# A change to a kernel

A Trainium2 kernel in Tile. Each change is traced through the code before it is run; then its result is given, and at the end why.

## The inputs

From the reference program:

~~~python
D_MODEL = 1024
BATCH = 1
SEQ = 256
DEPTH = 2
MEM_LEN = 256
POOL_WIDTH = 512
POOL_GROUPS = 4
POOL_WINDOWS = (2, 4, 8, 16)
POOL_GROUP_DIM = POOL_WIDTH // POOL_GROUPS
SGU_WIDTH = 512
SGU_GROUPS = 4
SGU_GROUP_DIM = SGU_WIDTH // SGU_GROUPS
CHUNK = 128
IN_COLS = POOL_WIDTH + 2 * SGU_WIDTH + 2 * D_MODEL
XATTN_HEADS = 4
XATTN_HEAD_DIM = D_MODEL // XATTN_HEADS
D_FF = 2816
N_EXPERTS = 8
TOP_K = 2
D_FF_EXPERT = 3584
N_DENSE = (DEPTH + 1) // 2
N_MOE = DEPTH // 2
EPS = 1e-6
kernel_name = "hybrid_pool_sgu_xattn_moe_trunk"
_drawn_inputs = setup_inputs
def setup_inputs(seed: int = 0) -> dict:
    key = jax.random.key(seed)
    ks = jax.random.split(key, 32)
    f32 = jnp.float32
    def nrm(k, shape, scale):
        return jax.random.normal(k, shape, f32) * scale
    def gain(k, shape):
        return 1.0 + 0.02 * jax.random.normal(k, shape, f32)
    return {
        "x": nrm(ks[0], (BATCH, SEQ, D_MODEL), 1.0),
        "mem": nrm(ks[1], (BATCH, MEM_LEN, D_MODEL), 1.0),
        "norm_mem": gain(ks[2], (D_MODEL,)),
        "norm_mix": gain(ks[3], (DEPTH, D_MODEL)),
        "w_in": nrm(ks[4], (DEPTH, D_MODEL, IN_COLS), D_MODEL ** -0.5),
        "pool_mix": nrm(ks[5], (DEPTH, POOL_GROUPS, POOL_GROUP_DIM, POOL_GROUP_DIM), POOL_GROUP_DIM ** -0.5),
        "pool_scale": 1.0 + 0.1 * jax.random.normal(ks[6], (DEPTH, POOL_WIDTH), f32),
        "sgu_ln_g": gain(ks[7], (DEPTH, SGU_WIDTH)),
        "sgu_ln_b": nrm(ks[8], (DEPTH, SGU_WIDTH), 0.02),
        "w_spatial": nrm(ks[9], (DEPTH, SGU_GROUPS, CHUNK, CHUNK), CHUNK ** -0.5),
        "b_spatial": 1.0 + 0.1 * jax.random.normal(ks[10], (DEPTH, SGU_GROUPS, CHUNK), f32),
        "w_branch_a": nrm(ks[11], (DEPTH, POOL_WIDTH, D_MODEL), POOL_WIDTH ** -0.5),
        "w_branch_b": nrm(ks[12], (DEPTH, SGU_WIDTH, D_MODEL), SGU_WIDTH ** -0.5),
        "w_out": nrm(ks[13], (DEPTH, D_MODEL, D_MODEL), D_MODEL ** -0.5),
        "norm_xattn": gain(ks[14], (DEPTH, D_MODEL)),
        "w_xq": nrm(ks[15], (DEPTH, D_MODEL, D_MODEL), D_MODEL ** -0.5),
        "w_xkv": nrm(ks[16], (DEPTH, D_MODEL, 2 * D_MODEL), D_MODEL ** -0.5),
        "w_xo": nrm(ks[17], (DEPTH, D_MODEL, D_MODEL), D_MODEL ** -0.5),
        "norm_ffn": gain(ks[18], (DEPTH, D_MODEL)),
        "w_ff_gu": nrm(ks[19], (N_DENSE, D_MODEL, 2 * D_FF), D_MODEL ** -0.5),
        "w_ff_down": nrm(ks[20], (N_DENSE, D_FF, D_MODEL), D_FF ** -0.5),
        "w_router": nrm(ks[21], (N_MOE, D_MODEL, N_EXPERTS), D_MODEL ** -0.5),
        "w_moe_gu": nrm(ks[22], (N_MOE, N_EXPERTS, D_MODEL, 2 * D_FF_EXPERT), D_MODEL ** -0.5),
        "w_moe_down": nrm(ks[23], (N_MOE, N_EXPERTS, D_FF_EXPERT, D_MODEL), D_FF_EXPERT ** -0.5),
        "norm_final": gain(ks[24], (D_MODEL,)),
    }
def setup_inputs(seed=0):
    import zlib
    import numpy as np
    out = dict(_drawn_inputs(seed))
    spreads = {}
    factors = {'norm_mem': 4.905,
     'sgu_ln_g': 4.553,
     'sgu_ln_b': 4.648,
     'norm_xattn': 8.0,
     'norm_final': 8.166,
     'norm_ffn': 2.996}
    for name, (base, spread) in spreads.items():
        noise = np.random.default_rng([zlib.crc32(name.encode()), seed]).standard_normal(out[name].shape)
        drawn = base * np.exp(spread * noise) if base else spread * noise
        out[name] = __import__('jax').numpy.asarray(drawn.astype(out[name].dtype))
    for name, factor in factors.items():
        out[name] = (out[name] * factor).astype(out[name].dtype)
    return out
~~~

## The kernel

This version passes the check below. Parts that the changes do not touch are left out, as marked.

~~~python
from contextlib import ExitStack
import numpy as np
import concourse.bass as bass
import concourse.tile as tile
from concourse import mybir
from concourse.bass import ds
from concourse._compat import with_exitstack
F32 = mybir.dt.float32
F32R = mybir.dt.float32r
I32 = mybir.dt.int32
U32 = mybir.dt.uint32
AF = mybir.ActivationFunctionType
ALU = mybir.AluOpType
AX = mybir.AxisListType
PSUM = bass.MemoryType.PSUM
D = 1024
T = 256
NT = 2
KB = 8
DEPTH = 2
HEADS = 4
D_FF = 2816
NE = 8
D_FE = 3584
EPS = 1e-6
WINDOWS = (2, 4, 8, 16)
BIG = 4096.0
NJ = D_FF // 256
EJ = D_FE // 512
EC = 6 * EJ
C_BAND = 0
C_FIRST = C_BAND + 512
C_OFF = C_FIRST + 512
C_END = C_OFF + 64
K_PART = 128
K_RANK = 129
K_LESS = 137
K_END = 145
S_WSP = 0
S_MIX = 512
S_END = 1024
S_LN = S_END
V_SCALE = 0
V_BSP = 4
V_END = 8
BACC = {"dynamic_dma_scratch_size": 1024}
LOOK_FIRST = 3
LOOK = 2
LOOK_PHASE = 2
SPARE = {15: "r8", 17: "w4"}
WEIGHT_BUFS = {"raw": 15, "whi": 4, "wlo": 4}
ACT_BUFS = {"w4": 2, "w2": 9, "r8": 4, "sel": 2}
SPLIT = ((0, 0), (0, 1), (1, 0))
RANK = (-1, 4, 0, 1, 5, 2, 6, 3)
NARROW = (1, 4, 6)
FEW = 4
LAST = ((0, 0, (0, 1)), (0, 1, (0, 1)), (1, 0, (0, 1)), (1, 1, (0,)), (1, 1, (1,)))
def nothing():
    pass
class Trunk:
    def __init__(self, ctx, tc, a, out):
        self.tc, self.nc, self.a, self.out = tc, tc.nc, a, out
        ep = ctx.enter_context
        self.cp = ep(tc.tile_pool(name="const", bufs=1))
        self.wp = Slots(ep(tc.tile_pool(name="weights", bufs=1)), WEIGHT_BUFS)
        self.ap = Slots(ep(tc.tile_pool(name="act", bufs=1)), ACT_BUFS)
        self.sp = ep(tc.tile_pool(name="small", bufs=4))
        self.pp = ep(tc.tile_pool(name="psum", bufs=8, space=PSUM))
        self.cst = self.cp.tile([128, K_END], F32, name="cst")
        self.x = [self.cp.tile([128, D], F32, name=f"x{t}") for t in range(NT)]
        self.pending = []
        self.fetched = None
        self.nhalf = self.cp.tile([128, NT], F32, name="nhalf")
        head = self.cp.tile([128, 128 + KB], F32, name="head")
        self.head, self.ident, self.mem_g = head, head[:, :128], head[:, 128:]
        self.scl = self.cp.tile([128, DEPTH * V_END], F32, name="scl")
        mem_r = self.cp.tile([128, NT], F32, name="mem_r")
        self.mem_r = [mem_r[:, t:t + 1] for t in range(NT)]
    def bank(self):
        return self.pp.tile([128, 512], F32, name="bank", tag="bank")
    def small(self, n, dt=F32):
        return self.sp.tile([128, n], dt, name=f"small{n}", tag=f"small{n}{dt}")
    def fetch(self, src, tag="raw"):
        if tag == "w4":
            raw = [self.ap.tile([128, 1024], F32, name="raw", tag=tag) for _ in range(2)]
            for h in range(2):
                self.fetched = self.nc.sync.dma_start(raw[h], src[:, h * 1024:(h + 1) * 1024])
            return raw
        raw = (self.wp if tag == "raw" else self.ap).tile([128, 2048], F32, name="raw", tag=tag)
        self.fetched = self.nc.sync.dma_start(raw, src)
        return [raw[:, :1024], raw[:, 1024:]]
    def half(self, r, pool=False):
        hi = self.wp.tile([128, 2, 512], F32R, name="whi")
        lo = self.wp.tile([128, 2, 512], F32R, name="wlo")
        h2 = hi.rearrange("p a b -> p (a b)")
        i = self.nc.scalar.activation(h2, r, AF.Copy)
        engine = self.nc.gpsimd if pool else self.nc.vector
        j = engine.tensor_tensor(lo.rearrange("p a b -> p (a b)"), r, h2.bitcast(F32), op=ALU.subtract)
        self.halved = i, j
        return hi, lo
    def weights(self, src):
        raw = self.fetch(src)
        return [self.half(raw[0]), self.half(raw[1])]
    def products(self, terms, first, last, late=None):
        mm = self.nc.tensor.matmul
        seen = set()
        for ps, a, w in terms:
            for v in a:
                mm(ps, v, w[0], start=first and id(ps) not in seen, stop=False)
                seen.add(id(ps))
        def low():
            left = [id(ps) for ps, _, _ in terms]
            for ps, a, w in terms:
                left.remove(id(ps))
                mm(ps, a[0], w[1], start=False, stop=last and id(ps) not in left)
        if late is None:
            low()
# ... lines 118 to 121 left out
    def split(self, hi, lo, src, engine=None):
        self.nc.scalar.activation(hi, src, AF.Copy)
        (engine or self.nc.vector).tensor_tensor(lo, src, hi.bitcast(F32), op=ALU.subtract)
    def accumulate(self, ps, lhs, halves, k0=0, first=True, last=True):
        for j, (hi, lo) in enumerate(halves):
            self.products([(ps, lhs(k0 + 2 * j + i), (hi[:, i], lo[:, i])) for i in range(2)],
                          first and j == 0, last and j == len(halves) - 1)
            if j == min(1, len(halves) - 1):
                self.flush()
        return ps
    def block(self, lhs, w, i, nchunk, ahead=None):
        stream = ahead or Stream(self, [w[c] for c in range(i * nchunk, (i + 1) * nchunk)])
        def one(t):
            return self.accumulate(self.bank(), lhs[t], stream.take(2 * nchunk))
        return [lambda: one(0), lambda: one(1)]
    def rstd(self, ms, r=None, n=1):
        v = self.small(n)
        self.nc.gpsimd.tensor_scalar_add(v, ms, EPS)
        r = self.small(n) if r is None else r
        self.nc.gpsimd.tensor_tensor(r, v, self.nhalf[:, :n], op=ALU.pow)
        return r
    def gain(self, row, g=None):
        g = self.wp.tile([128, 2048], F32, name="gain", tag="raw")[:, :D] if g is None else g
        with self.tc.issue_after(self.fetched.ins) if self.fetched else ExitStack():
            self.nc.sync.dma_start(g, bass.AP(tensor=row.tensor, offset=row.offset, ap=[[0, 128], [1, D]]))
        return g
    def rms(self, pool, x, g):
        nc = self.nc
        hn = pool.tile([128, D], F32, name="hn", tag="w4")
        ms = self.small(1)
        nc.scalar.activation(hn, x, AF.Square, scale=1.0 / 32.0, accum_out=ms)
        r = self.rstd(ms)
        nc.vector.scalar_tensor_tensor(hn, x, r, g, op0=ALU.mult, op1=ALU.mult)
        return hn
    def new_t(self, pool, tag="r8"):
        v = pool.tile([128, 2, KB, 128], F32R, name="tsplit", tag=tag)
        return v[:, 0], v[:, 1]
    def transpose_half(self, src, q, dst, scale=None):
        ps = self.bank()
        for i in range(4):
            k = 4 * q + i
            self.nc.tensor.transpose(ps[:, i * 128:(i + 1) * 128], src[:, k * 128:(k + 1) * 128], self.ident)
        h = dst[0][:, 4 * q:4 * q + 4].rearrange("p a b -> p (a b)")
        l = dst[1][:, 4 * q:4 * q + 4].rearrange("p a b -> p (a b)")
        if scale is None:
            self.split(h, l, ps)
        else:
            self.nc.scalar.activation(h, ps, AF.Copy, scale=scale)
            self.nc.vector.scalar_tensor_tensor(l, ps, scale, h.bitcast(F32), op0=ALU.mult, op1=ALU.subtract)
    def transposed(self, pool, src, tag="r8"):
        dst = self.new_t(pool, tag)
        for q in range(2):
            self.transpose_half(src, q, dst)
        return self.by_block(*dst)
    @staticmethod
    def by_block(hi, lo):
        return lambda k: (hi[:, k], lo[:, k])
    @staticmethod
    def by_cols(hi, lo, t):
        return lambda k: (hi[:, k, t * 128:(t + 1) * 128], lo[:, k, t * 128:(t + 1) * 128])
    def residual(self, ps, t, n):
        xs = self.x[t][:, n * 512:(n + 1) * 512]
        self.nc.vector.tensor_tensor(xs, xs, ps, op=ALU.add)
    def mixer_params(self, l):
        nc, a, P = self.nc, self.a, self.ap
        prm = self.wp.tile([128, 2048], F32, name="prm", tag="raw")
        nc.sync.dma_start(prm[:, :S_END], a["prm"][l])
        row = a["ln"][l]
        nc.sync.dma_start(prm[:, S_END:],
                          bass.AP(tensor=row.tensor, offset=row.offset, ap=[[0, 128], [1, 1024]]))
        wsp = P.tile([128, 4, 128], F32, name="wsp", tag="w2")
        nc.gpsimd.affine_select(wsp, prm[:, S_WSP:S_WSP + 512].rearrange("p (g t) -> p g t", g=4),
                                pattern=[[0, 4], [1, 128]], compare_op=ALU.is_ge, fill=0.0,
                                base=0, channel_multiplier=-1)
        return prm, wsp
    def mixer(self, l, h, m, ahead):
        nc, a, P = self.nc, self.a, self.ap
        w = a["w_in"][l]
        def act(ps, func, name, scale=1.0):
            s = P.tile([128, 512], F32, name=name, tag="w2")
            nc.scalar.activation(s, ps, func, scale=scale)
            return s
# ... lines 204 to 208 left out
        c = self.wp.tile([128, 2048], F32, name="bands", tag="raw")
# ... lines 210 to 226 left out
        asp = P.tile([128, 2, 4, T], F32R, name="asp", tag="r8")
# ... lines 228 to 270 left out
        last = self.block(h, w, 6, 2)
        gb.append([act(last[0](), AF.Tanh, "gate", 0.5)])
        ssp = P.tile([128, 2, 4, T], F32R, name="ssp", tag="r8")
# ... lines 274 to 283 left out
        def turn(t, q):
            if q == 0:
                mt.append(self.new_t(P))
            self.transpose_half(m[t], q, mt[t], 0.5)
# ... lines 288 to 305 left out
        def out(t, kh, ns=(0, 1), parts=(0, 1)):
            for n in ns:
                if (kh, n) not in halves:
                    halves[kh, n] = self.weights(w[2 * kh + n])
                if kh == 0:
                    ys[t, n] = self.bank()
                for i in parts:
                    self.accumulate(ys[t, n], lhs(t), halves[kh, n][i:i + 1], 4 * kh + 2 * i,
                                    kh == i == 0, kh == i == 1)
                if kh == 1 and 1 in parts:
                    self.residual(ys[t, n], t, n)
        return out
    def to_fp32_transposed(self, ps, dst, scale):
        s = self.ap.tile([128, 512], F32, name="td", tag="w2")
        self.nc.scalar.activation(s, ps, AF.Copy, scale=scale)
        def turn():
            pt = self.bank()
            for i in range(4):
                self.nc.tensor.transpose(pt[:, i * 128:(i + 1) * 128], s[:, i * 128:(i + 1) * 128], self.ident)
            self.split(*dst, pt.rearrange("p (a b) -> p a b", a=4))
        self.pending.append(turn)
    def flush(self):
        todo, self.pending = self.pending, []
        for f in todo:
            f()
    def keys(self, l, n, ahead=None, first=None):
        def one(t, f, then):
            ps = f() if first is None or t else first
            then()
            if (n, t) == (0, 0):
                self.kt = [self.wp.tile([128, KB, 256], F32R, name="kt", tag="raw") for _ in range(2)]
            self.to_fp32_transposed(ps, [k[:, 4 * n:4 * n + 4, t * 128:(t + 1) * 128] for k in self.kt], self.mem_r[t])
        fs = self.block(self.mem_t, self.a["w_xkv"][l], n, 2, ahead)
        return [lambda then=nothing: one(0, fs[0], then), lambda then=nothing: one(1, fs[1], then)]
    def values(self, l, n):
        def one(t, f, then):
            ps = f()
            then()
            if (n, t) == (0, 0):
                self.v = [self.wp.tile([128, NT, D], F32R, name="v", tag="raw") for _ in range(2)]
            hi, lo = [v[:, t, n * 512:(n + 1) * 512] for v in self.v]
            self.nc.scalar.activation(hi, ps, AF.Copy, scale=self.mem_r[t])
            self.nc.vector.scalar_tensor_tensor(lo, ps, self.mem_r[t], hi.bitcast(F32), op0=ALU.mult, op1=ALU.subtract)
        fs = self.block(self.mem_t, self.a["w_xkv"][l], 2 + n, 2)
        return [lambda then=nothing: one(0, fs[0], then), lambda then=nothing: one(1, fs[1], then)]
    def attend(self, q, hp, prs):
        nc, P = self.nc, self.ap
        s = P.tile([128, 512], F32, name="td", tag="w2")
# ... lines 354 to 358 left out
        qt = [P.tile([128, 4, 128], F32R, name="qt", tag="w2") for _ in range(2)]
# ... lines 360 to 372 left out
        pr = P.tile([128, 512], F32, name="pr", tag="w2")
# ... lines 374 to 384 left out
    def mix_values(self, hp, prs, ot):
        nc, P = self.nc, self.ap
        prt = []
        for i in range(2):
# ... lines 389 to 393 left out
            prt.append([P.tile([128, 2, T], F32R, name="prt", tag="w2") for _ in range(2)])
# ... lines 395 to 407 left out
    def attention(self, l, h, fill, ahead, rest=False):
        a, P = self.a, self.ap
        fill = list(fill)
        ot, ch, prs = [], {}, [[], []]
        def start(hp, t, f):
            ps = f()
            ch[hp, t] = self.attend(ps, hp, prs[hp])
            next(ch[hp, t])
        def step(*which):
            for c in which:
                next(ch[c])
        def filler():
            if fill:
                fill.pop(0)()
        q0 = self.block(h, a["w_xq"][l], 0, 2, ahead)
        q1 = self.block(h, a["w_xq"][l], 1, 2)
        out = self.out_proj(lambda t: self.by_cols(*ot, t), a["w_xo"][l])
        start(0, 0, q0[0])
        start(0, 1, q0[1])
        step((0, 0))
        start(1, 0, q1[0])
        step((0, 0), (0, 1))
        start(1, 1, q1[1])
        step((0, 1), (1, 0))
        ot += [P.tile([128, KB, T], F32R, name="ot", tag="r8") for _ in range(2)]
        mix = [self.mix_values(hp, prs[hp], ot) for hp in range(2)]
        filler()
        next(mix[0])
        step((1, 0), (1, 1))
        filler()
        while len(fill) > 1:
            filler()
        next(mix[0])
        step((1, 1))
        filler()
        out(0, 0)
        next(mix[1])
        out(1, 0)
        next(mix[1])
        if not rest:
            for n in range(2):
                out(0, 1, (n,))
                out(1, 1, (n,))
            return
        out(0, 1)
        return lambda *which: out(1, 1, *which)
    def gate(self, pool, g, u, n):
        s = pool.tile([128, n * 128], F32, name="sg", tag="w2")
        self.nc.scalar.activation(s, g, AF.Silu)
        self.nc.vector.tensor_tensor(s, s, u, op=ALU.mult)
        return s
    def turn(self, pool, s, n):
        ps = self.bank()
        for i in range(n):
            self.nc.tensor.transpose(ps[:, i * 128:(i + 1) * 128], s[:, i * 128:(i + 1) * 128], self.ident)
        hi = pool.tile([128, n, 128], F32R, name="hghi", tag="w2")
        lo = pool.tile([128, n, 128], F32R, name="hglo", tag="w2")
        self.split(hi.rearrange("p a b -> p (a b)"), lo.rearrange("p a b -> p (a b)"), ps[:, :n * 128])
        return hi, lo
    def dense_ffn(self, l, h, ahead):
        a, P = self.a, self.ap
        y = [[self.bank() for _ in range(2)] for _ in range(NT)]
        def down(j, hg):
            halves = self.weights(a["w_ff_down"][l // 2][j])
            for t in range(NT):
                for i, (hi, lo) in enumerate(halves):
                    self.products([(y[t][n], (hg[t][0][:, i], hg[t][1][:, i]), (hi[:, n], lo[:, n])) for n in range(2)],
                                  j == 0 and i == 0, j == NJ - 1 and i == 1)
                if j == NJ - 1:
                    for n in range(2):
                        self.residual(y[t][n], t, n)
# ... lines 479 to 490 left out
    def moe(self, l, last):
        nc, tc, a, P = self.nc, self.tc, self.a, self.ap
# ... lines 493 to 495 left out
        wg = P.tile([128, KB * NE + KB], F32, name="wr", tag="w2")
# ... lines 497 to 500 left out
        tri = P.tile([128, 2, 128], F32R, name="tri", tag="w2")
# ... lines 502 to 504 left out
        xs = [P.tile([128, D], F32, name="xs", tag="w4") for _ in range(NT)]
        g = self.gain(a["norm_ffn"][l], xs[1])
        htd = [P.tile([128, 2, D], F32R, name="htd", tag="r8") for _ in range(NT)]
        rs = P.tile([128, NT], F32, name="rs")
        rs = [rs[:, t:t + 1] for t in range(NT)]
        ms = [self.small(1) for _ in range(NT)]
        route = P.tile([128, NT, 4 * NE], F32, name="route", tag="w2")
        mx = [route[:, t, :NE] for t in range(NT)]
        ix = [P.tile([128, NE], U32, name=f"ix{t}") for t in range(NT)]
        fx = [route[:, t, NE:NE + 2] for t in range(NT)]
        oh = [route[:, t, 2 * NE:].rearrange("p (a e) -> p a e", a=2) for t in range(NT)]
        mask = [P.tile([128, NE], F32R, name=f"mask{t}") for t in range(NT)]
        table, placed = [P.tile([128, 6, NE], F32, name=n) for n in ("table", "placed")]
        pos, comb = [table[:, t] for t in range(NT)], [table[:, NT + t] for t in range(NT)]
        count = P.tile([128, 1 + NE], I32, name="count")
        base = table[:, 2 * NT + 1]
        shift = P.tile([128, 128], F32R, name="shift")
        nc.vector.tensor_scalar(shift, iota, self.cst[:, K_PART:K_PART + 1], -64.0, op0=ALU.subtract, op1=ALU.is_equal)
        hts = P.tile([128, NT, KB, 128], F32, name="ht", tag="r8")
        def scaled(t, n):
            cs = slice(n * 512, (n + 1) * 512)
            nc.vector.tensor_tensor(xs[t][:, cs], self.x[t][:, cs], g[:, cs], op=ALU.mult)
        def factor(t):
            nc.scalar.activation(htd[t][:, 0], self.x[t], AF.Square, scale=1.0 / 32.0, accum_out=ms[t])
            self.rstd(ms[t], rs[t])
        def high(t):
            nc.scalar.activation(htd[t][:, 0], xs[t], AF.Copy, scale=rs[t])
        def low(t, cs=slice(0, D)):
            nc.vector.scalar_tensor_tensor(htd[t][:, 1, cs], xs[t][:, cs], rs[t], htd[t][:, 0, cs].bitcast(F32),
                                           op0=ALU.mult, op1=ALU.subtract)
        def flip(t, q, scalar):
            ps = self.bank()
            for i in range(4):
                k = 4 * q + i
                nc.tensor.transpose(ps[:, i * 128:(i + 1) * 128], self.x[t][:, k * 128:(k + 1) * 128], self.ident)
            hq = hts[:, t, 4 * q:4 * q + 4].rearrange("p a b -> p (a b)")
            if scalar:
                nc.scalar.activation(hq, ps, AF.Copy)
            else:
                nc.vector.tensor_copy(hq, ps)
        def logits(t, ps, q):
            for k in range(4 * q, 4 * q + 4):
                nc.tensor.matmul(ps[:, :8 * NE], hts[:, t, k], wr[:, k, None, :].to_broadcast([128, 8, NE]),
                                 start=k == 0, stop=k == KB - 1)
        def top(t, ps):
            nc.vector.max(mx[t], ps[:, :NE])
            nc.vector.max_index(ix[t], mx[t], ps[:, :NE])
            nc.vector.tensor_copy(fx[t], ix[t][:, 0:2])
            nc.vector.tensor_tensor(oh[t], iota[:, None, :NE].to_broadcast([128, 2, NE]),
                                    fx[t][:, :, None].to_broadcast([128, 2, NE]), op=ALU.is_equal)
            nc.vector.tensor_tensor(mask[t], oh[t][:, 0], oh[t][:, 1], op=ALU.add)
            nc.vector.tensor_scalar(pos[t], mask[t].bitcast(F32), -BIG, BIG, op0=ALU.mult, op1=ALU.add)
        def place(t, ps):
            nc.vector.tensor_tensor(pos[t], pos[t], ps[:, :NE], op=ALU.add)
        def choose(pcol, places=(0,)):
            s = P.tile([128, len(places), 128], F32R, name="sel")
            for i, p in enumerate(places):
                if p in NARROW:
                    nc.vector.tensor_scalar(s[:, i].rearrange("p (a b) -> p a b", a=2),
                                            iota[:, None, :64].to_broadcast([128, 2, 64]), pcol[:, i:i + 1], None,
                                            op0=ALU.is_equal)
                else:
                    nc.vector.tensor_scalar(s[:, i], iota, pcol[:, i:i + 1], None, op0=ALU.is_equal)
            return s
        def spans(places):
            if places[0] in NARROW:
                return [slice(0, 64), slice(64, 192)], slice(64, 256)
            ends = [128 * i + (64 if p in NARROW else 128) for i, p in enumerate(places)]
            return [slice(128 * i, e) for i, e in enumerate(ends)], slice(0, ends[-1])
        def collect(ps, ks, t, v, sel, places=(0,)):
            w = 512 // len(ks)
            cols = spans(places)[1]
            moving = sel.rearrange("p n s -> p (n s)")[:, cols]
            for i, k in enumerate(ks):
                nc.tensor.matmul(ps[:, i * w:i * w + cols.stop - cols.start], htd[t][:, v, k * 128:(k + 1) * 128],
                                 moving, start=t == 0 and i == 0, stop=t == NT - 1 and i == len(ks) - 1)
        def gathered(ps, ks, v, xg, places=(0,)):
            p = ps.rearrange("p (k c) -> p k c", k=len(ks))
            for x, cols in zip(xg, spans(places)[0]):
                dst = x[v][:, ks[0]:ks[-1] + 1] if len(x) == 2 else x[0][:, ks[0]:ks[-1] + 1, 64 * v:64 * v + 64]
                if v == 0:
                    nc.scalar.activation(dst, p[:, :, cols], AF.Copy)
                else:
                    nc.vector.tensor_copy(dst, p[:, :, cols])
        def slot_tiles(places):
            res = []
            for p in places:
                if p in NARROW:
                    res.append([P.tile([128, KB, 128], F32R, name="xg", tag="w4")])
                else:
                    x = P.tile([128, 2, KB, 128], F32R, name="xg", tag="r8")
                    res.append([x[:, v] for v in range(2)])
            return res
        def slots(sel, n):
            ps = self.bank()
            for e in range(n):
                for t in range(NT):
                    o = (NT * e + t) * 128
                    nc.tensor.transpose(ps[:, o:o + 128], sel[t][:, e].bitcast(F32), self.ident)
            st = P.tile([128, n, T], F32R, name="selt", tag="w2")
            nc.vector.tensor_copy(st, ps[:, :n * T].rearrange("p (n t) -> p n t", n=n))
            return [st[:, e] for e in range(n)]
        def prepare(places, res):
            p0 = places[0]
            sel = [choose(placed[:, t, p0:p0 + len(places)], places) for t in range(NT)]
            yield
            yield
            xg = slot_tiles(places)
            yield from gather(sel, xg, places)
            res += zip(xg, [[st] for st in slots(sel, len(places))])
        def gather(sel, xg, places=(0,)):
            n = len(xg)
            for k in range(0, KB, 4 // n):
                ks = list(range(k, k + 4 // n))
                for v in range(2):
                    ps = self.bank()
                    for t in range(NT):
                        collect(ps, ks, t, v, sel[t], places)
                    gathered(ps, ks, v, xg, places)
                    yield
        def up(src, j, xg):
            g = self.accumulate(self.bank(), xg, self.weights(src(6 * j)) + self.weights(src(6 * j + 1)))
            u = self.accumulate(self.bank(), xg, self.weights(src(6 * j + 2)) + self.weights(src(6 * j + 3)))
            return self.gate(P, g, u, 4)
        def down(src, j, hg, y):
            halves = self.weights(src(6 * j + 4)) + self.weights(src(6 * j + 5))
            for i, (hi, lo) in enumerate(halves):
                self.products([(y[n], (hg[0][:, i], hg[1][:, i]), (hi[:, n], lo[:, n])) for n in range(2)],
                              j == 0 and i == 0, j == EJ - 1 and i == 3)
        def scatter(y, st, ccol, n, whole=False):
            ys = []
            if whole:
                st = st.bitcast(F32)
            def parts():
                for _ in range(1 if whole else 2):
                    ys.append(P.tile([128, 512], F32 if whole else F32R, name="ysplit", tag="w2"))
                if whole:
                    nc.scalar.activation(ys[0], y[n], AF.Copy)
                else:
                    self.split(ys[0], ys[1], y[n])
            def add(t):
                ps = self.bank()
                for v in range(len(ys)):
                    nc.tensor.matmul(ps, st[:, t * 128:(t + 1) * 128], ys[v], start=v == 0, stop=v == len(ys) - 1)
                x = self.x[t][:, n * 512:(n + 1) * 512]
                nc.vector.scalar_tensor_tensor(x, ps, ccol[t], x, op0=ALU.mult, op1=ALU.add)
            return [parts] + [lambda t=t: add(t) for t in range(NT)]
        def scatter_all(y, st, ccol):
            fs = [scatter(y, st, ccol, n) for n in range(2)]
            for i in range(1 + NT):
                for f in fs:
                    f[i]()
        def down_last(srcs, hg, late, y, st, ccol):
            srcs = [s.rearrange("p (i n c) -> p i n c", i=2, n=2) for s in srcs]
            raws = [self.wp.tile([128, 4, 512], F32, name="raw", tag="raw") for _ in range(2)]
            for n, c, i in LAST:
                nc.sync.dma_start(raws[n][:, 2 * c + i[0]:2 * c + i[-1] + 1], srcs[c][:, i[0]:i[-1] + 1, n])
            w = [[], []]
            def part(n, m, engine=None):
                k = len(w[n])
                hi, lo = [self.wp.tile([128, m, 512], F32R, name=v) for v in ("whi", "wlo")]
                self.split(hi, lo, raws[n][:, k:k + m], engine)
                w[n] += [(hi[:, i], lo[:, i]) for i in range(m)]
            def mul(n, *ks):
                self.products([(y[n], (hg[0][:, k], hg[1][:, k]), w[n][k]) for k in ks], False, ks[-1] == 3, late)
            fs = [scatter(y, st[0], ccol, n, n == 1) for n in range(2)]
            part(0, 2)
            part(0, 2)
            mul(0, 0, 1)
            part(1, 2)
            mul(0, 2, 3)
            part(1, 1, nc.gpsimd)
            part(1, 1)
            mul(1, 0, 1)
            fs[0][0]()
            mul(1, 2)
            mul(1, 3)
            late[0]()
            fs[0][1]()
            fs[1][0]()
            fs[0][2]()
            self.finish_squares(0)
            for f in fs[1][1:]:
                f()
            self.finish_squares(1)
            self.finish_rows()
        def gates():
# ... lines 692 to 712 left out
            more = P.tile([128, m, m], F32, name="more", tag="w2")
# ... lines 714 to 717 left out
            at = P.tile([128, m, m], F32, name="at", tag="w2")
# ... lines 719 to 721 left out
            each = P.tile([128, 6, m, m], F32, name="each", tag="w2")
            nc.vector.tensor_tensor(each, at[:, None].to_broadcast([128, 6, m, m]),
                                    table[:, :, None, 1:].to_broadcast([128, 6, m, m]), op=ALU.mult)
            nc.vector.tensor_reduce(placed[:, :, 1:], each, axis=AX.X, op=ALU.add)
            nc.vector.tensor_copy(placed[:, :, 0], table[:, :, 0])
            yield
            nc.vector.tensor_scalar(base[:, 1:], rank, float(FEW), -64.0, op0=ALU.is_ge, op1=ALU.mult)
            nc.vector.memset(base[:, :1], 0.0)
            used, most = self.small(NE), self.small(1)
            nc.vector.tensor_tensor(used, placed[:, 2 * NT], self.cst[:, K_LESS:K_LESS + NE], op=ALU.add)
            nc.vector.tensor_reduce(most, used, axis=AX.X, op=ALU.max)
            nc.vector.tensor_copy(count[:, :1], most)
            nc.vector.tensor_copy(count[:, 1:], placed[:, 2 * NT + 1])
        steps = [(p, j) for p in range(NE) for j in range(EJ)]
        order = []
        for i, (p, j) in enumerate(steps):
            order += [(p, 6 * j + c) for c in range(4)]
            if i:
                p, j = steps[i - 1]
                order += [(p, 6 * j + c) for c in (4, 5)]
        first = []
        def chunk(p, c):
            if p == 0:
                return w_moe[c]
            if not first:
                first.extend(nc.values_load(count[0:1, 1 + q:2 + q], engines=[mybir.EngineType.SP], min_val=0,
                                            max_val=(NE - 1) * EC) for q in range(1, NE))
            return w_moe[ds(first[p - 1] + c, 1)].rearrange("a p c -> p (a c)")
        with tc.manual_schedule(engines={mybir.EngineType.DVE, mybir.EngineType.Activation}):
            feed = Stream(self, [lambda o=o: chunk(*o) for o in order], LOOK_FIRST, spare=SPARE, tail=True)
            scaled(0, 0)
            scaled(0, 1)
            factor(0)
            last((0,))
            flip(0, 0, True)
            flip(0, 1, False)
# ... lines 758 to 760 left out
            feed.take(2, True)
            last((1,), (0,))
            lg = [self.bank() for _ in range(NT)]
            logits(0, lg[0], 0)
            logits(0, lg[0], 1)
            top(0, lg[0])
            last((1,), (1,))
            flip(1, 0, True)
            pp = [self.bank() for _ in range(NT)]
# ... lines 770 to 772 left out
            flip(1, 1, True)
            sel = [choose(pos[0][:, 0:1])]
            scaled(1, 1)
            low(0)
# ... lines 777 to 780 left out
            for k, v, ps in bank[:3]:
                collect(ps, range(k, k + 4), 0, v, sel[0])
            top(1, lg[1])
            feed.take(3, True)
            nc.tensor.matmul(pp[1][:, :NE], tri, mask[1], start=False, stop=True)
            for k, v, ps in bank[3:]:
                collect(ps, range(k, k + 4), 0, v, sel[0])
            place(1, pp[1])
            sel.append(choose(pos[1][:, 0:1]))
            high(1)
            xg = slot_tiles((0,))
# ... lines 792 to 809 left out
        with tc.If(n > 128):
            for _ in self.finish_start():
                pass
            with tc.For_i(0, NE, 1) as e:
                src = lambda i: w_moe[ds(e * EC + i, 1)].rearrange("a p c -> p (a c)")
                for more in range(2):
                    pc, cc = [], []
                    for t in range(NT):
# ... lines 818 to 823 left out
                        nc.vector.tensor_copy(c1, comb[t][:, ds(e, 1)])
                        pc.append(p1)
                        cc.append(c1)
                    sel = [choose(p) for p in pc]
                    st = slots(sel, 1)[0]
                    xg = slot_tiles((0,))
                    for _ in gather(sel, xg):
                        pass
                    xg = self.by_block(*xg[0])
                    y = [self.bank() for _ in range(2)]
                    for j in range(EJ):
                        down(src, j, self.turn(P, up(src, j, xg), 4), y)
                    scatter_all(y, st, cc)
# ... lines 837 to 839 left out
    def experts(self, feed, steps, xg, st, prepare, scatter, gate, placed, shift, down_last, end):
        P, nc = self.ap, self.nc
        nxt = [(xg, [])]
        nxt_st = nxt[0][1]
        aside = [lambda: nxt_st.extend(st())]
        late = []
        def work(terms, first, last, late=None):
            hi, lo = feed.next()
            self.products([t(hi, lo) for t in terms], first, last, late)
            if aside:
                f = aside[0]
                if callable(f):
                    aside.pop(0)()
                elif next(f, self) is self:
                    aside.pop(0)
        def project(ps, x, then=nothing):
            for i in range(4):
                work([lambda hi, lo, k=k: (ps, [v[:, 2 * i + k] for v in x], (hi[:, k], lo[:, k])) for k in range(2)],
                     i == 0, i == 3)
                if i == 1:
                    then()
            return ps
        def down(j, hg, y, part, late=None):
            for i in part:
                work([lambda hi, lo, n=n: (y[n], [v[:, i] for v in hg], (hi[:, n], lo[:, n])) for n in range(2)],
                     j == 0 and i == 0, j == EJ - 1 and i == 3, late)
        def folding(ps):
            low = P.tile([128, 512], F32R, name="fold", tag="w2")
            nc.scalar.activation(low, ps, AF.Copy)
            return lambda: nc.tensor.matmul(ps, shift, low, start=False, stop=True, skip_group_check=True)
        def wide(s, hg):
            hg += self.turn(P, s, 4)
        def narrow(s, hg):
            ps = self.bank()
            for i in range(4):
                nc.tensor.transpose(ps[:, i * 128:(i + 1) * 128], s[:, i * 128:(i + 1) * 128], self.ident)
            both = P.tile([128, 4, 128], F32R, name="hg", tag="w2")
            p = ps.rearrange("p (a b) -> p a b", a=4)
            self.split(both[:, :, :64], both[:, :, 64:], p[:, :, :64])
            hg.append(both)
        last = None
        for e, j in steps:
            few = e in NARROW
            if j == 0:
                cur = nxt.pop(0)
                feed.look = LOOK if e else LOOK_FIRST
            x = cur[0]
            s = P.tile([128, 512], F32, name="sg", tag="w2")
            hg = []
            g = project(self.bank(), x)
            if few:
                fold = folding(g)
                def folded(g=g, s=s, fold=fold):
                    fold()
                    nc.scalar.activation(s, g, AF.Silu)
                u = project(self.bank(), x, folded)
                fold = folding(u)
            else:
                nc.scalar.activation(s, g, AF.Silu)
                u = project(self.bank(), x)
                nc.vector.tensor_tensor(s, s, u, op=ALU.mult)
            if last:
                down(*last, range(0, 2))
                if few:
                    fold()
                    nc.vector.tensor_tensor(s, s, u, op=ALU.mult)
                else:
                    wide(s, hg)
                down(*last, range(2, 4), late if (e, j) == (NE - 1, EJ - 1) else None)
                if few:
                    narrow(s, hg)
            else:
                aside += [nothing] * 2 + [lambda s=s, hg=hg: wide(s, hg)]
            if j == 0:
                if last:
                    aside += self.scattering(scatter, *ends)
                y = [self.bank() for _ in range(2)]
                ends = y, cur[1], [placed[:, NT + t, e:e + 1] for t in range(NT)]
            if (e, j) == (0, 1):
                aside.append(gate)
            if j == (2 if e else 4) and e % 2 == 0 and e + 1 < NE:
                aside.append(prepare(range(e + 1, min(e + 3, NE)), nxt))
            if (e, j) == (NE - 1, 2):
                aside.append(self.finish_start())
            last = j, hg, y
        down_last(end(), hg, late, *ends)
    def scattering(self, scatter, y, st, ccol):
        fs = [scatter(y, st[0], ccol, n) for n in range(2)]
        res = [fs[0][0], fs[1][0]]
        for f in fs[0][1:] + fs[1][1:]:
            res += [f, nothing, nothing]
        return res
    def finish_start(self):
        nc, P = self.nc, self.ap
        self.g = P.tile([128, D], F32, name="gain", tag="w4")
        row = P.tile([1, D], F32, name="row", tag="w4")
        nc.sync.dma_start(row, self.a["norm_final"].rearrange("(a d) -> a d", a=1))
        ones = P.tile([1, 128], F32R, name="ones", tag="sel")
        nc.vector.tensor_scalar(ones, self.cst[0:1, :128], 0.0, None, op0=ALU.is_ge)
        xg = P.tile([128, NT, D], F32, name="xg", tag="r8")
        self.xg = [xg[:, t] for t in range(NT)]
        self.ms = [self.small(NT) for _ in range(2)]
        yield
        for n in range(2):
            cs = slice(n * 512, (n + 1) * 512)
            hi, lo = [P.tile([1, 512], F32R, name="grow", tag="w2") for _ in range(2)]
            self.split(hi, lo, row[:, cs], nc.gpsimd)
            yield
            yield
            ps = self.bank()
            nc.tensor.matmul(ps, ones, hi, start=True, stop=False)
            nc.tensor.matmul(ps, ones, lo, start=False, stop=True)
            nc.scalar.activation(self.g[:, cs], ps, AF.Copy)
            yield
    def finish_squares(self, n):
        nc = self.nc
        cs = slice(n * 512, (n + 1) * 512)
        for t in range(NT):
            sq = self.ap.tile([128, 512], F32, name="sq", tag="w2")
            nc.scalar.activation(sq, self.x[t][:, cs], AF.Square, scale=1.0 / 32.0, accum_out=self.ms[n][:, t:t + 1])
            if n == 0:
                nc.gpsimd.tensor_tensor(self.xg[t][:, cs], self.x[t][:, cs], self.g[:, cs], op=ALU.mult)
# ... lines 962 to 975 left out
    def run(self):
        self.nc.vector.memset(self.nhalf, -0.5)
        self.layers()
    def load(self):
        nc, a, P = self.nc, self.a, self.ap
        nc.sync.dma_start(self.head, a["head"])
        mem = P.tile([128, NT, D], F32, name="mem", tag="r8")
        mg = P.tile([128, NT, D], F32, name="mg", tag="r8")
        ms = [mem[:, t] for t in range(NT)]
        nc.sync.dma_start(ms[0], a["mem"][:128])
        raw = self.wp.tile([128, 2048], F32, name="raw", tag="raw")
        raw = [[raw[:, :1024], raw[:, 1024:]]]
# ... lines 988 to 993 left out
        def factor(t):
            v = self.small(1)
            nc.scalar.activation(mg[:, t], ms[t], AF.Square, scale=1.0 / 32.0, accum_out=v)
            self.rstd(v, self.mem_r[t])
        def turn(t, q):
            ps = self.bank()
            for i in range(4):
                k = 4 * q + i
                nc.tensor.transpose(ps[:, i * 128:(i + 1) * 128], ms[t][:, k * 128:(k + 1) * 128], self.ident)
            f = mg[:, t, q * 512:(q + 1) * 512]
            nc.vector.tensor_tensor(f.rearrange("p (a b) -> p a b", a=4), ps.rearrange("p (a b) -> p a b", a=4),
                                    self.mem_g[:, 4 * q:4 * q + 4, None].to_broadcast([128, 4, 128]), op=ALU.mult)
            h, l = [d[:, 4 * q:4 * q + 4].rearrange("p a b -> p (a b)") for d in dst[t]]
            return lambda: self.split(h, l, f)
        with self.tc.manual_schedule(engines={mybir.EngineType.DVE, mybir.EngineType.Activation}):
            factor(0)
            fs = [turn(0, 0), turn(0, 1)]
            fs[0]()
            halves = [self.half(raw[0][0])]
            fs[1]()
            halves.append(self.half(raw[0][1]))
            ps = self.accumulate(self.bank(), self.mem_t[0], halves, 0, True, False)
            factor(1)
            halves.append(self.half(raw[1][0]))
            halves.append(self.half(raw[1][1]))
            fs = [turn(1, 0), turn(1, 1)]
            fs[0]()
# ... lines 1021 to 1025 left out
    def normed(self, row, fill, ahead=None):
        g = self.gain(row)
        hn = [self.rms(self.ap, x, g) for x in self.x]
        res = []
        with ExitStack() as order:
            def split_ahead():
                ahead.take(LOOK_PHASE)
                for i in self.halved:
                    order.enter_context(self.tc.issue_after(i.ins))
            for t in range(NT):
                if t < len(fill):
                    fill[t](split_ahead if t == len(fill) - 1 and ahead else nothing)
                res.append(self.transposed(self.ap, hn[t]))
        return res, hn
    def layers(self):
        nc, a = self.nc, self.a
# ... lines 1042 to 1046 left out
        def ahead(w):
            return Stream(self, [w[0], w[1]])
# ... lines 1049 to 1052 left out
        h, _ = self.normed(a["norm_xattn"][0], k[0, 1], s)
        self.attention(0, h, v[0, 0] + v[0, 1], s)
        s = ahead(a["w_ff_gu"][0])
        h, _ = self.normed(a["norm_ffn"][0], k[1, 0], s)
        self.dense_ffn(0, h, s)
        s = ahead(a["w_in"][1])
        h, m = self.normed(a["norm_mix"][1], k[1, 1], s)
        self.mixer(1, h, m, s)
        s = ahead(a["w_xq"][1])
        h, _ = self.normed(a["norm_xattn"][1], v[1, 0], s)
        self.moe(1, self.attention(1, h, v[1, 1], s, True))
class Stream:
    def __init__(self, trunk=None, chunks=(), look=0, got=(), spare={}, tail=False):
        self.trunk, self.got, self.raw = trunk, list(got), None
        self.look, self.tail, self.used = look, tail, 0
        self.todo = [(c, h, spare.get(i, "raw")) for i, c in enumerate(chunks) for h in range(2)]
    def take(self, n, pool=False):
        while len(self.got) < n:
            src, h, tag = self.todo.pop(0)
            if h == 0:
                self.raw = self.trunk.fetch(src() if callable(src) else src, tag)
            self.got.append(self.trunk.half(self.raw[h], pool or self.tail and not self.todo))
        return self.got[:n]
    def next(self):
        self.used += 1
        ahead = min(self.used + self.look, len(self.got) + len(self.todo))
        return self.take(ahead)[self.used - 1]
class Slots:
    def __init__(self, pool, bufs):
        self.pool, self.bufs = pool, bufs
    def tile(self, shape, dt, name=None, tag=None):
        return self.pool.tile(shape, dt, name=name, tag=tag or name, bufs=self.bufs.get(tag or name, 1))
@with_exitstack
def trunk_kernel(ctx: ExitStack, tc: tile.TileContext, a, out: bass.AP):
    Trunk(ctx, tc, a, out).run()
def _moving(w):
    k, n = w.shape
    return w.reshape(k // 512, 4, 128, n // 512, 512).transpose(3, 0, 2, 1, 4).reshape(-1, 128, 2048)
def _moving_k(w):
    k, n = w.shape
    return w.reshape(k // 512, 4, 128, n // 512, 512).transpose(0, 3, 2, 1, 4).reshape(-1, 128, 2048)
def _rows(w):
    return w.reshape(w.shape[0] // 256, 2, 128, D).transpose(0, 2, 1, 3).reshape(-1, 128, 2048)
def _bands():
    c = np.zeros((128, C_END), np.float32)
    t = np.arange(T)
    for g, w in enumerate(WINDOWS):
        lag = t[None, :] - t[:, None]
        band = np.where((lag >= 0) & (lag < w), np.float32(1.0) / np.minimum(t + 1, w).astype(np.float32)[None, :],
                        np.float32(0.0))
        band = (band - np.eye(T)).astype(np.float32)
        c[:, C_BAND + g * 128:C_BAND + (g + 1) * 128] = band[128:, 128:]
        c[:, C_FIRST + g * 128:C_FIRST + (g + 1) * 128] = band[:128, :128]
        c[:, C_OFF + g * 16:C_OFF + (g + 1) * 16] = band[:128, 128:144]
    return c
def _counts():
    i = np.arange(128, dtype=np.float32)
    less = [64.0 if p in NARROW else 0.0 for p in range(NE)]
    row = np.concatenate([i, [0.0], RANK, less]).astype(np.float32)
    c = np.tile(row, (128, 1))
    c[:, K_PART] = i
    return c
def _layout(i):
    i = {k: np.asarray(v) for k, v in i.items()}
    r = {"x": i["x"][0], "mem": i["mem"][0], "cst": _counts(), "bands": _bands(), "norm_final": i["norm_final"],
         "head": np.concatenate([np.eye(128, dtype=np.float32), i["norm_mem"].reshape(KB, 128).T], axis=1)}
    for n in ("norm_mix", "norm_xattn", "norm_ffn"):
        r[n] = i[n]
# ... lines 1121 to 1148 left out
def kernel(**inputs):
# ... lines 1150 to 1153 left out
    for name, arr in _layout(inputs).items():
        arrays[f"in_{name}"] = arr
        aps[name] = nc.dram_tensor(f"in_{name}", arr.shape, mybir.dt.from_np(arr.dtype), kind="ExternalInput").ap()
    out = nc.dram_tensor("out", (T, D), F32, kind="ExternalOutput").ap()
# ... lines 1158 to 1162 left out
~~~

## The check

Each version is built for the chip and then run in the instruction-level simulator with its race detector on. The run must end, and the outputs must be finite and agree with the reference within bounds. A version can fail by a data race, a semaphore race, a deadlock, NaN or inf, wrong values, a read of memory that it has not written, or a refusal by the build. The simulator fills memory that was never written with NaN and refuses most reads of bytes that still belong to an earlier tile. Tile gives a tile its slot at its first write; tiles of one tag take their slots in the order in which the code first writes them, while other ready work may be reordered; a deadlock over slots is found when the kernel is built.

## Change 1, to the kernel above

~~~diff
--- before.py
+++ after.py
@@ -47,13 +47,15 @@
 LOOK_FIRST = 3
 LOOK = 2
 LOOK_PHASE = 2
-SPARE = {15: "r8", 17: "w4"}
-WEIGHT_BUFS = {"raw": 15, "whi": 4, "wlo": 4}
-ACT_BUFS = {"w4": 2, "w2": 9, "r8": 4, "sel": 2}
+SPARE = {14: "r8"}
+WEIGHT_BUFS = {"raw": 14, "whi": 4, "wlo": 4}
+ACT_BUFS = {"w4": 3, "w2": 11, "r8": 4, "sel": 2}
 SPLIT = ((0, 0), (0, 1), (1, 0))
-RANK = (-1, 4, 0, 1, 5, 2, 6, 3)
-NARROW = (1, 4, 6)
+RANK = (-1, 4, 0, 5, 1, 6, 2, 3)
+NARROW = (1, 3, 5)
 FEW = 4
+LAG = 3
+AHEAD = {(0, 0): (1,), (0, 4): (2, 3), (2, 3): (4, 5), (4, 3): (6, 7)}
 LAST = ((0, 0, (0, 1)), (0, 1, (0, 1)), (1, 0, (0, 1)), (1, 1, (0,)), (1, 1, (1,)))
 def nothing():
     pass
@@ -567,7 +569,7 @@
                     nc.vector.tensor_scalar(s[:, i], iota, pcol[:, i:i + 1], None, op0=ALU.is_equal)
             return s
         def spans(places):
-            if places[0] in NARROW:
+            if places[0] in NARROW and len(places) > 1:
                 return [slice(0, 64), slice(64, 192)], slice(64, 256)
             ends = [128 * i + (64 if p in NARROW else 128) for i, p in enumerate(places)]
             return [slice(128 * i, e) for i, e in enumerate(ends)], slice(0, ends[-1])
@@ -591,6 +593,8 @@
             for p in places:
                 if p in NARROW:
                     res.append([P.tile([128, KB, 128], F32R, name="xg", tag="w4")])
+                elif p == NE - 2:
+                    res.append([P.tile([128, KB, 128], F32R, name="xg", tag="w4") for _ in range(2)])
                 else:
                     x = P.tile([128, 2, KB, 128], F32R, name="xg", tag="r8")
                     res.append([x[:, v] for v in range(2)])
@@ -732,7 +736,7 @@
             nc.vector.tensor_reduce(most, used, axis=AX.X, op=ALU.max)
             nc.vector.tensor_copy(count[:, :1], most)
             nc.vector.tensor_copy(count[:, 1:], placed[:, 2 * NT + 1])
-        steps = [(p, j) for p in range(NE) for j in range(EJ)]
+        steps = braided()
         order = []
         for i, (p, j) in enumerate(steps):
             order += [(p, 6 * j + c) for c in range(4)]
@@ -877,13 +881,14 @@
             p = ps.rearrange("p (a b) -> p a b", a=4)
             self.split(both[:, :, :64], both[:, :, 64:], p[:, :, :64])
             hg.append(both)
-        last = None
+        last, held, done = None, {}, None
         for e, j in steps:
             few = e in NARROW
             if j == 0:
-                cur = nxt.pop(0)
+                x, back = nxt.pop(0)
+                held[e] = x, [], (back, [placed[:, NT + t, e:e + 1] for t in range(NT)])
                 feed.look = LOOK if e else LOOK_FIRST
-            x = cur[0]
+            x, y, ends = held[e]
             s = P.tile([128, 512], F32, name="sg", tag="w2")
             hg = []
             g = project(self.bank(), x)
@@ -910,19 +915,19 @@
                     narrow(s, hg)
             else:
                 aside += [nothing] * 2 + [lambda s=s, hg=hg: wide(s, hg)]
+            if done:
+                aside += self.scattering(scatter, *done)
+            done = (y, *ends) if j == EJ - 1 else None
             if j == 0:
-                if last:
-                    aside += self.scattering(scatter, *ends)
-                y = [self.bank() for _ in range(2)]
-                ends = y, cur[1], [placed[:, NT + t, e:e + 1] for t in range(NT)]
-            if (e, j) == (0, 1):
+                y += [self.bank() for _ in range(2)]
+            if (e, j) == (0, 0):
                 aside.append(gate)
-            if j == (2 if e else 4) and e % 2 == 0 and e + 1 < NE:
-                aside.append(prepare(range(e + 1, min(e + 3, NE)), nxt))
+            if (e, j) in AHEAD:
+                aside.append(prepare(AHEAD[e, j], nxt))
             if (e, j) == (NE - 1, 2):
                 aside.append(self.finish_start())
             last = j, hg, y
-        down_last(end(), hg, late, *ends)
+        down_last(end(), hg, late, *done)
     def scattering(self, scatter, y, st, ccol):
         fs = [scatter(y, st[0], ccol, n) for n in range(2)]
         res = [fs[0][0], fs[1][0]]
@@ -1061,6 +1066,12 @@
         s = ahead(a["w_xq"][1])
         h, _ = self.normed(a["norm_xattn"][1], v[1, 0], s)
         self.moe(1, self.attention(1, h, v[1, 1], s, True))
+def braided():
+    a, b, rest = [[(p, j) for p in ps for j in range(EJ)] for ps in ((0, 2, 4), (1, 3, 5), (6, 7))]
+    res = a[:LAG]
+    for i in range(len(b)):
+        res += [b[i]] + a[i + LAG:i + LAG + 1]
+    return res + rest
 class Stream:
     def __init__(self, trunk=None, chunks=(), look=0, got=(), spare={}, tail=False):
         self.trunk, self.got, self.raw = trunk, list(got), None
~~~

### Trace

1. Hunks in order.
 - Constants: `SPARE` keeps one entry, chunk 14 into "r8". Tag "raw" goes 15→14, "w4" 2→3, "w2" 9→11. `RANK` is permuted and `NARROW` changes. `LAG` and `AHEAD` are new.
 - `spans`: the narrow-first branch now needs two places.
 - `slot_tiles`: place 6 takes two "w4" tiles.
 - `steps = braided()`: order of experts and of weight chunks.
 - `experts`: per-expert state in `held`; `done` drives scattering; the gate and prepares move.
 - `down_last(..., *done)`; the new function `braided`.

2. Space. "raw" loses 8192 bytes per partition, "w4" gains 4096, and "w2" gains 2×2048. The net is 0. Place 6's tiles are 8·128·4 = 4096 bytes, the "w4" size. The selt tile with n=2 is 2048 bytes. No growth.

3. `braided`. `a` is 21 steps of experts 0, 2, 4; `b` is 21 of 1, 3, 5. The result is a0,a1,a2,b0,a3,b1,a4,b2,a5,...,b17,a20,b18,b19,b20, then 14 steps of 6 and 7. That is 3+21+18+14 = 56, each step once. First steps come as 0,1,2 (a7, before b5),3 (b7),4 (a14),5 (b14),6,7, which matches `nxt.pop(0)` against `AHEAD` filling 1, (2,3), (4,5), (6,7).

4. Do the chunks match their consumers? `order` puts four chunks of step i and then chunks 4,5 of `steps[i-1]`. `experts` does two `project` calls (8 halves), then `down(*last, ...)` (4 halves), with `last` the previous step in the braid. They match. `down_last` takes the final (7,6), whose down chunks are absent from `order`.

5. Is place 1 ready when b0 pops it? Step 0 makes 8 works and its first consumes the `st` lambda. Then `aside` is nothing, nothing, wide, gate, prepare(1). Items run at works 9, 10, 11, and the gate starts at 12. prepare((1,)) has two bare yields plus `range(0, 8, 4)` times 2 = 4, so 7 calls. b0 starts after work 32. Works 12 to 32 are 21, leaving 14 calls to the gate. `gates` is partly left out; one yield is printed, and its shown and omitted span is about 45 lines, so more than 13 yields is implausible.

6. Is `count` written before `values_load`? Chunk 16 is the first of place 1, half 33. With look 3 it is fetched at used=30, before that work's aside. The gate has works 12 to 29, 18 calls, to write `count[:, 1:]`. The bound in step 5 is tighter, so the read follows the write if the gate is of the printed kind. The DVE work behind count needs only chunks fetched earlier, so SP waiting there makes no cycle.

7. `wide` of (0,0) runs at work 11, and `down(*last, range(0, 2))` begins at work 17. `hg` is filled.

8. Shapes of the new place groups. For (1,), `ends=[64]` gives span 0:64; `w = 128`; each matmul writes 64 columns at i·128, and `gathered` reads `p[:, :, 0:64]`, only written columns. The first matmul has start, and the Trainium skill's PSUM page says bits cleared by it make later writes without it overwrite, so the other column groups are right. `dst` is 64 wide, at `64 * v`. For (2,3) and (4,5), `ends=[128,192]`, with w=256. For (6,7), `ends=[128,256]`. Place 6's list has two tiles, so `len(x) == 2` takes `x[v][:, ks...]`, the same indexing `project` uses.

9. Ranks. Old narrow places 1,4,6 carried ranks 4,5,6; new places 1,3,5 carry `RANK` 4,5,6 too. `_counts` builds `less` from `NARROW`, and `base` compares `rank` with `FEW`. Consistent.

10. `held`. `y += [...]` extends the list object stored in `held[e]`, so later steps and `done` see the two banks. `done` is set at j=6; the next step runs that step's `down` first and only then adds `self.scattering(scatter, *done)`. Arguments are y, back, ccol, as the signature wants. For expert 0, `back` is `nxt_st`, filled at work 1.

11. PSUM: can 8 banks cycle? Two experts' y hold 4. g is released by its Silu; u and one transpose bank follow; an aside takes one at a time. Expert 0's y: down ends in b4, `parts` run at a7's works 1 and 2, and expert 2's y is first written in b5's down. For expert 1: down ends in a9, parts in b7, and expert 3's y is written in a10. At most four y banks are live, with four left for about three.

12. htd0 and htd1 last through the (6,7) gather, and `gather` reads them again under `tc.If(n > 128)`. Order after hts and the htd pair, up to place 7: xg0, raw 14, xg2, xg4, xg7. Raw 14 takes hts' slot after the logits and is halved during step 2, before xg2 is gathered after a4. xg4 comes after a10, xg0 having ended at a6. xg7 comes after a17, xg2 having ended at a13. Live count stays at 4. Place 6 in "r8" would make five, but it goes to "w4".

13. "w4", three slots. xs0 and xs1 are followed by xg1. xg3 comes after a4, xs long finished. xg5 comes after a10, xg1 having ended at b6, before a10. The (6,7) pair needs two beside xg5; xg3's last read is b13, before a17. gain and row come at (7,2), after place 6's last step. No cycle.

14. "w2", eleven slots. Suspicion: st tiles now live three at once plus four ysplit. In a7: st0, st1, st23 = 3; narrow hg of b4 = 1; s = 1; ysplit 4 until work 6, then 2; new hg 2 after work 10. The peak is 9. In b7: st 2, wide hg 2, ysplit 4, fold 1, s 1, at most 10. In (6,1): 2+2+1+4 = 9. Gate temporaries beside route, st0, hg and s reach about 10 in the printed lines. It fits.

15. "sel" with two slots: the first pair is read by `slots` at work 1; each prepare's pair ends before the next prepare. `feed.look` falls to 2 at b0 and `take` then returns a prefix already got; whi/wlo keep four.

16. "raw" at 14: long holders outside the experts are mem_t 2, kt 2, v 2, prm, bands and gain, so streaming keeps slots. Some phases (`mixer`, `layers`) are left out, so their exact peak cannot be formed.

17. Tail: expert 6's scattering is queued in (7,0), 14 items, and finish_start after (7,2); about 48 works follow, so x is complete for `finish_squares`.

18. Weighing. No fault was followed to a failure. The riskiest new access is SP's read of `count` for chunk 16 at work 30, closed by `aside.append(gate)` at (0,0) giving eighteen calls; next is "w2" pressure, peak 10 of 11. The remaining doubt lies in unprinted `gates` temporaries and the lost "raw" slot. The forecast is a pass.

Verdict before the run: it passes the check (chance of passing: 80 in 100).

### Result

The version passed the check. It also gave the right result on a Trainium2 chip.

## Why change 1 passed

A near version deadlocked:

~~~text
DeadlockException: Deadlock detected!
Tile gain_13232 (needed by I-13279, InstActivation from kernel.py::957) is waiting for a slot of tag 'w4' of pool 'act' (bufs=3); all of that tag's slots are held by row_13233, xg_10447, xg_10448.
Tile raw_13627 (needed by I-13628, InstDMACopy from kernel.py::92) is waiting for a slot of tag 'raw' (without tag= or offset=, a tile's tag is its name) of pool 'weights' (bufs=14); all of that tag's slots are held by raw_13282, raw_13308, raw_13335, raw_13366, raw_13390, raw_13412, raw_13436, raw_13458, raw_13481, raw_13512, raw_13536, raw_13558, raw_13582, raw_13604.
[cut]
~~~

From that version to this one:

~~~diff
--- before.py
+++ after.py
@@ -594,5 +594,5 @@
                 if p in NARROW:
                     res.append([P.tile([128, KB, 128], F32R, name="xg", tag="w4")])
-                elif p == NE - 1:
+                elif p == NE - 2:
                     res.append([P.tile([128, KB, 128], F32R, name="xg", tag="w4") for _ in range(2)])
                 else:
~~~

The easiest place to break is the three-slot tag "w4" at (7,2). `finish_start` is queued at the end of that step and in (7,3) first writes `row` and `gain`, both `tag="w4"`, while expert 7 is still to be projected up to (7,6). `elif p == NE - 2:` gives the "w4" pair to place 6. Its last read is in (6,6), so two or more slots are free when `row` and then `gain` are first written. Place 7 lives in one "r8" tile, beside slots that earlier `xg` tiles have left.

With `NE - 1` the pair belongs to place 7, which `project` reads until (7,6). The message shows that state: "w4" is held by `row_13233`, `xg_10447` and `xg_10448`, and `gain_13232`, needed by I-13279, an InstActivation, waits for a slot. That fits `nc.scalar.activation(self.g[:, cs], ps, AF.Copy)`. In the printed part of `moe` the Activation engine is under `manual_schedule`, so the later `half` copies likely stay behind that write. The fourteen `raw` tiles then fill and the next load waits. Without those weights (7,6) never comes, and the pair is never released.

The deciding rule is that a slot is held until its tile's last use, here a read; the message, which names the holders, agrees with it. The near version was stopped at build, so it is not run on a chip.

The trace in hindsight. The forecast was right. Step 13 decided it, with step 12: place 7 goes to "r8", and "gain and row come at (7,2), after place 6's last step", and `gain` is the tile on which the near version stuck. The "(7,2)" is where the item is queued; its calls run in (7,3), which changes nothing in the argument. Step 13 did not draw out that place 7 in "w4" would lock. The recounted figures hold: 56 steps, 21 works less 7 calls giving 14, chunk 16 fetched at work 30, at most 10 of 11 "w2" slots, 48 works after (7,2). Steps 5, 6 and 14 leaned on the left-out part of `gates` and guessed its yields and temporaries; step 16 left the "raw" peak in `mixer` and `layers` open. The passing build and run settle those doubts for this version.

To carry over. When a change moves a long-lived tile to another tag, list that tag's later first writes and check, for each one that would find all the tag's other slots held, that no work which the tile's last use needs stays behind it in the order of the engine that must do the write. Here that decides which of two neighbouring experts may hold the "w4" pair.
